# A change to a kernel

A Trainium2 kernel in raw Bass. Each change is traced through the code before it is run; then its result is given, and at the end why.

## The inputs

From the reference program:

~~~python
D_MODEL = 1024
BATCH = 1
SEQ = 256
DEPTH = 2
GRID_W = 64
CTX_LEN = 256
N_HEADS = 8
Q_LORA = 256
KV_LORA = 128
QK_NOPE = 64
QK_ROPE = 32
V_HEAD = 64
ATT_WIDTH = N_HEADS * V_HEAD
ATT_SCALE = (QK_NOPE + QK_ROPE) ** -0.5
ROPE_BASE = 10000.0
Q_BLOCK = 128
FOURIER_WIDTH = 256
POOL_WINDOWS = (2, 4, 8, 16)
POOL_GROUP = 64
POOL_WIDTH = POOL_GROUP * len(POOL_WINDOWS)
N_BRANCH = 3
IN_WIDTH = Q_LORA + KV_LORA + QK_ROPE + FOURIER_WIDTH + POOL_WIDTH + N_BRANCH * D_MODEL
SPLITS = (Q_LORA, Q_LORA + KV_LORA, Q_LORA + KV_LORA + QK_ROPE,
          Q_LORA + KV_LORA + QK_ROPE + FOURIER_WIDTH,
          Q_LORA + KV_LORA + QK_ROPE + FOURIER_WIDTH + POOL_WIDTH)
PEER_HEADS = 8
N_KEYS = 128
N_EXPERTS = N_KEYS * N_KEYS
PEER_QDIM = 256
PEER_TOPK = 16
TOKEN_BLOCK = 128
EPS = 1e-6
N_A_LAYERS = DEPTH // 2
N_B_LAYERS = DEPTH - N_A_LAYERS
D_FF = ((8 * D_MODEL // 3) + 127) // 128 * 128
CONV_WIDTH = 31
HEAD_DIM = 128
N_HEADS_2 = D_MODEL // HEAD_DIM
def setup_inputs(seed=0):
    out = dict(first_inputs(seed))
    for name, value in second_inputs(seed + 1).items():
        if name != "x":
            out[name + "_2"] = value
    return out
def setup_inputs(seed=0):
    import zlib
    import numpy as np
    out = dict(_drawn_inputs(seed))
    spreads = {}
    factors = {'norm1_g': 4.396,
     'norm2_g': 3.109,
     'b_gate': 8.0,
     'q_norm_g': 8.0,
     'kv_norm_g': 8.0,
     'pool_scale': 5.797,
     'ffn_norm_post_2': 3.587,
     'mix_norm_pre_2': 2.995,
     'mix_norm_post_2': 2.841,
     'kv_norm_2': 4.578}
    for name, (base, spread) in spreads.items():
        noise = np.random.default_rng([zlib.crc32(name.encode()), seed]).standard_normal(out[name].shape)
        drawn = base * np.exp(spread * noise) if base else spread * noise
        out[name] = __import__('jax').numpy.asarray(drawn.astype(out[name].dtype))
    for name, factor in factors.items():
        out[name] = (out[name] * factor).astype(out[name].dtype)
    return out
~~~

## The kernel

This version passes the check below. Parts that the changes do not touch are left out, as marked.

~~~python
from contextlib import ExitStack
import numpy as np
import concourse.bass as bass
from concourse import mybir
P = 128
D = 1024
KT = D // P
TOK = 256
TT = TOK // P
EPS = 1e-6
H = 8
NOPE, ROPE, VH = 64, 32, 64
# ... lines 13 to 18 left out
KEYS = 128
TOP = 16
NEG = -3.0e38
GROUP = 8
GROUPS = P // GROUP
# ... lines 24 to 27 left out
DIAGS = 8
# ... lines 29 to 34 left out
RUNS = {"c0": (1, 0), "x0": (0, 0), "x1": (0, 1), "c1": (1, 1)}
GATHERS = [(r, t) for r in ("x0", "c0", "x1") for t in range(TT)]
# ... lines 37 to 43 stand in the diff
    return [[("zF", r, 0)], [("zF", r, 1)], [("four", r, 0), ("q", r, 0)], [("four", r, 1), ("q", r, 1)], [("q", r, 2)], [("q", r, 3)]]
def heads(r):
# ... lines 46 to 270 left out
    wide, slots, last, used = first_chunks(), [], {}, {}
# ... lines 272 to 274 left out
        last[s], used[s] = n, used.get(s, 0) + 1
    return slots
def build(nc, A, out):
    f32, i32, u32, f32r = mybir.dt.float32, mybir.dt.int32, mybir.dt.uint32, mybir.dt.float32r
# ... lines 279 to 281 left out
    def sb(name, shape, dt=f32):
        t = ctx.enter_context(nc.sbuf_tensor(name, shape, dt))
        offset[name] = nc.sbuf_base - 4 * int(np.prod(shape[1:]))
        return t
# ... lines 286 to 288 left out
    def sem(name):
        return ctx.enter_context(nc.semaphore(name))
    with ctx:
# ... lines 292 to 298 left out
        mb = sb("mb", [P, D])
        wring = sb("wring", [P, SLOTS, SLOT_W])
        rows = sb("rows", [P, GROUP, D])
        zA = [sb("zA_in", [P, TT, WA]), sb("zA_ctx", [P, TT, WA])]
        kvmem = sb("kvmem", [P, H * 2 * TOK + 2 * TT * H * VH])
        kT = kvmem[:, 0:H * 2 * TOK].rearrange("p (h n) -> p h n", h=H)
        vv = kvmem[:, H * 2 * TOK:].rearrange("p (k n) -> p k n", n=H * VH)
        YT = sb("YT", [P, 512])
        ypT = sb("ypT", [P, 512])
        ident = sb("ident", [P, P])
# ... lines 309 to 314 stand in the diff
        hbg = sb("hbg", [P, 2, 24])
        ss = sb("ss", [P, 8])
        nwt = sb("nwt", [P, 8])
        nwi = sb("nwi", [P, 8], i32)
        minus_half = sb("minus_half", [P, 2])
        a8 = sb("a8", [P, GROUP])
        g1 = sb("g1", [P, GROUP])
        g2 = sb("g2", [P, GROUP])
# ... lines 323 to 328 stand in the diff
        idown = [sb(f"idown{n}", [P, GROUP], u32) for n in range(2)]
        iup = [sb(f"iup{n}", [P, GROUP], u32) for n in range(2)]
        U = sb("shared", [P, 10240])
# ... lines 332 to 365 left out
        fa, fb, ia, ib = (part(P) for _ in range(4))
# ... lines 367 to 422 left out
        attT_2 = part_of("attT_hi", "shared", 0, KT, TOK), part_of("attT_lo", "shared", 2 * KT * TOK + 6 * TOK, KT, TOK)
        dist = rows[:, 3, 512:1024].rearrange("p (t n) -> p t n", t=TT)
# ... lines 425 to 430 stand in the diff
        up_sum = ps[:, 4:6, :].rearrange("p b n -> p (b n)")
        h_ps = ps[:, 6:8, :].rearrange("p b n -> p (b n)")
        mm_done = sem("mm_done")
        bank_free = [sem(f"bank_free{b}") for b in range(8)]
        mark = {n: sem(n) for n in MARKS}
        chunk_in = [sem(f"chunk_in{n}") for n in range(SLOTS + ROW_SLOTS)]
        row_in = [sem(f"row_in{n}") for n in range(GROUP)]
        var_ready, rs_ready, half_set = sem("var_ready"), sem("rs_ready"), sem("half_set")
        ld_const, ld_x, ld_c, ld_gain, ld_keys, ld_mrow = (sem(n) for n in ("ld_const", "ld_x", "ld_c", "ld_gain", "ld_keys", "ld_mrow"))
        gain_used = sem("gain_used")
        dve_step, act_step = sem("dve_step"), sem("act_step")
        silu_t, silu_c = sem("silu_t"), sem("silu_c")
        down_done, upp_done, h_copied = sem("down_done"), sem("upp_done"), sem("h_copied")
# ... lines 444 to 450 stand in the diff
        chunk2_in = [sem(f"chunk2_in{n}") for n in range(SLOTS2)]
        hi_ready, lo_ready = sem("hi_ready"), sem("lo_ready")
        hT2_hi, att2_hi = sem("hT2_hi"), sem("att2_hi")
        gate_th, gu_step = sem("gate_th"), sem("gu_step")
        hid_ready, tap_ready, conv_h, conv_th, conv_u, conv_y, ln_d, ln_v, ln_z, ln_t, ln_s = (sem(n) for n in (
            "hid_ready", "tap_ready", "conv_h", "conv_th", "conv_u", "conv_y", "ln_d", "ln_v", "ln_z", "ln_t", "ln_s"))
        s2_ready, e2_ready, p2_ready = sem("s2_ready"), sem("e2_ready"), sem("p2_ready")
        out_done = sem("out_done")
        mm_at, job_bank, job_use, taken_at = {}, {}, {}, {}
# ... lines 460 to 465 left out
        def at_mark(eng, name, run, n):
            eng.wait_ge(mark[name], mark_base(name, run) + n)
        def at_mm(eng, key):
            eng.wait_ge(mm_done, mm_at[key])
            return ps[:, job_bank[key], :]
        def at_evac(eng, key):
            eng.wait_ge(bank_free[job_bank[key]], job_use[key])
        def release(ins, key):
            ins.then_inc(bank_free[job_bank[key]], 1)
        def taken(eng, run, banks):
            for b in banks:
                eng.wait_ge(bank_free[b], taken_at[run if run == "x1" else "x0", b])
        def norm_mark(run, k, n):
            firsts = {"c0": 0, "x0": 1, "x1": 4, "c1": 5}
            return (firsts[run] if k == 0 else {"x0": 2, "c0": 3, "x1": 6}[run]) * 2 + n
        def s_key(run, i, t):
# ... lines 482 to 490 stand in the diff
            lo, hi = max(n0, 2), min(n1, GROUPS - 1)
            for n in range(n0, min(n1, 2)):
                body(n)
            if hi - lo > 1:
                with eng.Fori(lo, hi) as n:
                    body(n)
            elif hi - lo == 1:
                body(lo)
            if n1 == GROUPS and n0 < GROUPS:
                body(GROUPS - 1)
        block = ctx.enter_context(nc.Block())
        @block.tensor
        def _(pe):
            count = [0]
# ... lines 505 to 513 stand in the diff
                job_bank[key], job_use[key] = b, uses[b]
                return ps[:, b, :]
            def ended(ins, key):
                count[0] += 1
                ins.then_inc(mm_done, 1)
# ... lines 519 to 528 left out
            def bcast(key, run, j, half):
                s, l = RUNS[run]
                cc = 2 * j + half
                at_evac(pe, ("mod", l, cc))
                qd, a = 32 * (cc % 4), cc // 4
# ... lines 534 to 540 stand in the diff
                a, pair = divmod(cc, 4)
                if pair == 0:
                    if uses[UPB]:
                        pe.wait_ge(bank_free[UPB], uses[UPB])
                    uses[UPB] += 1
                for k in (2 * pair, 2 * pair + 1):
                    w = chunk()
                    for n in range(4):
                        qd = 32 * n
# ... lines 550 to 696 left out
            def att(run, i):
# ... lines 698 to 715 left out
                if i >= 2:
                    hh = i - 2
                    for t in range(TT):
# ... lines 719 to 724 stand in the diff
                        last = pe.matmul(pv[po:po + VH, 0:TOK], vv[:, k, hh * VH:(hh + 1) * VH], pT[:, k, :],
                                         start=(k == 0), stop=(k == nk - 1), tile_position=(0, po))
# ... lines 727 to 732 stand in the diff
                        at_mark(pe, "pn", run, 2 * hh + t + 1)
                        if t == 0 or nk == 4:
                            b = job(pT_key(run, hh, t))
                        at_ = t * TOK if nk == 2 else 0
                        for k in range(nk):
                            last = pe.transpose(b[:, at_ + k * P:at_ + (k + 1) * P], pr[:, hh % 2, t, k * P:(k + 1) * P], ident[:, :])
# ... lines 739 to 783 left out
            def pq(run, c):
                if c == 0:
                    hT_ready()
                if c == 1:
                    pe.wait_ge(ld_keys, 16 * (["x0", "c0", "x1"].index(run) + 1))
# ... lines 789 to 805 left out
                if c < 8:
                    queries(c)
# ... lines 808 to 817 stand in the diff
                    if first and js[0] == 0 and G:
                        pe.wait_ge(sum_read, G)
                    for j in js:
                        s = HALF + j % HALF
                        pe.wait_ge(row_in[s], 32 * g + 16 * (32 * G + j // HALF + 1))
                        pe.wait_ge(diag_ready, 8 * g + (P * G + j + 1))
                        for half in range(2):
                            ins = pe.matmul(ps[:, UPB + half, :], diag[:, j % DIAGS, :], rows[:, s, half * 512:(half + 1) * 512],
                                            start=(first and j == 0), stop=(last and j == GROUP - 1), skip_group_check=True)
                        ins.then_inc(upp_done, 1)
                def group(n, stages_a=(), stages_b=()):
                    if not is_group(n, 0):
                        up(n - 1, range(HALF), first=is_group(n, 1))
                    elif G in JOINED:
                        up(GROUPS - 1, range(HALF), G=G - 1)
                    run_stages(stages_a)
                    if not is_group(n, 0):
                        up(n - 1, range(HALF, GROUP))
                    elif G in JOINED:
                        up(GROUPS - 1, range(HALF, GROUP), last=True, G=G - 1)
                    run_stages(stages_b)
# ... lines 839 to 842 left out
                else:
                    groups(pe, n0, n1, group)
                if n1 == GROUPS and G + 1 not in JOINED:
                    up(GROUPS - 1, range(GROUP), last=True)
            def gather(run, t, n0, n1, beside_a, beside_b):
                if run == "x1":
# ... lines 849 to 854 stand in the diff
                        pe.wait_ge(sum_read, G)
# ... lines 856 to 876 stand in the diff
                    bcast(("bf", run, t, half), run, 5, half)
            def fin(run, t):
# ... lines 879 to 884 left out
            def job2(key, wide=False):
                banks, r = (WIDE, "w") if wide else (ROT2, "a")
# ... lines 887 to 924 left out
            def gu(tag):
                hT2_ready(tag)
                n0, m0, use0, r0 = chunk2_no[0], count[0], list(uses), rots["a"]
# ... lines 928 to 1059 left out
            def qkv():
                for name, gi in (("k2", 0), ("v2", 0), ("q2", 1)):
                    hT2_ready("at", gi)
                    src = (hkT_2, hT_2)[gi]
# ... lines 1064 to 1109 left out
            def run_stages(stages):
                for name, *args in stages:
                    if name in program:
                        program[name](*args)
# ... lines 1114 to 1117 left out
        def _(act):
            own = [0]
            def alone(ins):
                own[0] += 1
                ins.then_inc(act_step, 1)
                act.wait_ge(act_step, own[0])
            def copy(dst, src, key, scale=None):
                release(act.activation(dst, src, ACT.Copy) if scale is None else act.activation(dst, src, ACT.Copy, scale=scale), key)
# ... lines 1126 to 1132 stand in the diff
                if k:
                    at_mark(act, "resid", run, 4)
# ... lines 1135 to 1185 left out
            def four(run, step):
# ... lines 1187 to 1195 left out
                for pair in range(2):
                    last = act.activation(ypT[:, pair * TOK:(pair + 1) * TOK], b[:, pair * TOK:(pair + 1) * TOK], ACT.Copy,
                                          scale=vecs[:, 29 * l + 3 + pair:29 * l + 4 + pair])
# ... lines 1199 to 1251 left out
            def gpre(run, dp, j):
# ... lines 1253 to 1257 left out
                dst = pair_of(gate_at(run, dp, j))
# ... lines 1259 to 1285 left out
            def tokens(G):
# ... lines 1287 to 1294 left out
                for half in range(2):
                    cols = slice(half * 512, (half + 1) * 512)
                    act.activation(h_ps[:, cols], h[RUNS[run][0]][:, t, cols], ACT.Copy).then_inc(h_copied, 1)
            def take(run):
# ... lines 1299 to 1305 stand in the diff
                            act.wait_ge(upp_done, 8 * g + (P * G - DIAGS + j + 1))
                        act.activation(diag[:, j % DIAGS, :], ident[:, :], ACT.Copy, scale=act8[:, j:j + 1]).then_inc(diag_ready, 1)
                def tanh(g):
                    act.wait_ge(gelu_in, g + (GROUPS * G + 1))
                    act.activation(th8[:, :], g2[:, :], ACT.Tanh, scale=GELU_C).then_inc(gelu_th, 1)
# ... lines 1311 to 1361 left out
            def gu(tag):
                m0, r0, n0 = gu_base[tag]
# ... lines 1364 to 1457 left out
            def run_stages(stages):
                for name, *args in stages:
                    if name in program:
                        program[name](*args)
            run_stages(ORDER + ORDER2)
        @block.vector
        def _(dve):
            own = [0]
            def v(ins):
                own[0] += 1
                ins.then_inc(dve_step, 1)
# ... lines 1469 to 1479 left out
            def tail_rsqrt(at_, t, width, factor=1.0):
                c = factor / width
                dve.wait_ge(ss2, SS2_AT[at_] + 1)
                v(dve.tensor_scalar(nwt[:, 4 + t:5 + t], ss[:, 2 * t:2 * t + 1], c, factor * EPS, ALU.mult, ALU.add))
                dve.wait_ge(ss2, SS2_AT[at_] + 2)
                dve.scalar_tensor_tensor(nwt[:, 6 + t:7 + t], ss[:, 2 * t + 1:2 * t + 2], c, nwt[:, 4 + t:5 + t], ALU.mult, ALU.add).then_inc(var_ready, 1)
                tails[0] += 1
            def first_rsqrt(at_):
                dve.wait_ge(ss2, SS2_AT[at_] + 2)
# ... lines 1489 to 1495 stand in the diff
                dve.tensor_scalar(cvec[:, :, :], cth[:, :, :], 0.5, None, ALU.mult).then_inc(silu_c, 1)
            def mod(l, cc):
# ... lines 1498 to 1501 left out
                for c in range(cc - 3, cc + 1):
                    key = ("mod", l, c)
                    b = at_mm(dve, key)
                    qd, a = 32 * (c % 4), c // 4
                    m = mrows[l][qd:qd + 2, a, :]
                    ins = dve.tensor_tensor(m, m, b[qd:qd + 2, :], ALU.add)
# ... lines 1508 to 1512 left out
            def norm(run, k):
# ... lines 1514 to 1525 left out
                for t in range(TT):
                    ins = dve.scalar_tensor_tensor(h[s][:, t, :], x[s][:, t, :], ss[:, 6 + t:7 + t], amul[:, :], ALU.mult, ALU.mult)
# ... lines 1528 to 1646 left out
            def top16(val, ind, src):
                v(dve.max(val[:, 0:8], src))
                dve.max_index(ind[:, 0:8], val[:, 0:8], src)
# ... lines 1650 to 1655 stand in the diff
                    at_evac(dve, ("sc", run, k))
                    for i in (2 * k, 2 * k + 1):
                        top16(sv[:, i, :], si[:, i, :], s_sb[:, t, i * KEYS:(i + 1) * KEYS])
# ... lines 1659 to 1679 left out
                for which, f, i_ in ((0, fa, ia), (1, fb, ib))[part_:part_ + 1]:
                    v(dve.tensor_tensor(e3, f[:, cols].unsqueeze(2).broadcast_to([P, heads_ * TOP, TOP]), iota[:, :].unsqueeze(1).broadcast_to([P, heads_ * TOP, TOP]), ALU.is_equal))
                    v(dve.tensor_tensor(e4, e4, sf4[:, hs, which, :].unsqueeze(2).broadcast_to([P, heads_, TOP, TOP]), ALU.mult))
                    v(dve.tensor_reduce(i_[:, cols], e3, axis=AX.X, op=ALU.add))
                if part_ == 0:
# ... lines 1685 to 1690 stand in the diff
                dve.tensor_tensor(gates[t][:, cols].rearrange("p (h k) -> p h k", k=TOP), te[:, hs, :],
                                  tsum[:, hs].unsqueeze(2).broadcast_to([P, heads_, TOP]), ALU.mult).then_inc(mark["route"], 1)
                at_mark(dve, "route", run, no)
            def by_turns(run, t, n0, n1, beside_a, beside_b):
                s = RUNS[run][0]
                G = GATHER_NO[run, t]
                def down(g, js, first=False):
                    if first and js[0] == 0:
                        dve.wait_ge(h_copied, 2 * G + 2)
                    for j in js:
                        s = j % HALF
                        dve.wait_ge(row_in[s], 32 * g + 16 * (32 * G + j // HALF + 1))
                        dve.tensor_tensor_reduce(out=rows[:, s, :], in0=rows[:, s, :], in1=h_ps, scale=1.0, scalar=0.0,
                                                 op0=ALU.mult, op1=ALU.add, accum_out=a8[:, j:j + 1]).then_inc(down_done, 1)
                def gelu(g):
                    base = 3 * GROUPS * G
                    dve.wait_ge(down_done, 8 * g + (P * G + GROUP))
                    dve.tensor_tensor(g1[:, :], a8[:, :], a8[:, :], ALU.mult).then_inc(gelu_step, 1)
                    dve.wait_ge(gelu_step, 3 * g + (base + 1))
                    dve.tensor_scalar(g1[:, :], g1[:, :], GELU_A, 1.0, ALU.mult, ALU.add).then_inc(gelu_step, 1)
                    dve.wait_ge(gelu_step, 3 * g + (base + 2))
                    dve.tensor_tensor(g2[:, :], g1[:, :], a8[:, :], ALU.mult).then_inc(gelu_in, 1)
                def act_of(g, first=False):
                    base = 3 * GROUPS * G
                    dve.wait_ge(gelu_th, g + (GROUPS * G + 1))
                    dve.scalar_tensor_tensor(g1[:, :], th8[:, :], 1.0, a8[:, :], ALU.add, ALU.mult).then_inc(gelu_step, 1)
# ... lines 1717 to 1719 left out
                    gt = gates[t][:, 0:GROUP] if first else gates[t][:, bass.ds(g * GROUP, GROUP)]
                    dve.tensor_tensor(act8[:, :], g1[:, :], gt, ALU.mult).then_inc(act_ready, 1)
                    dve.wait_ge(act_ready, g + (GROUPS * G + 1))
                def group(n, stages_a=(), stages_b=()):
                    first = is_group(n, 0)
                    down(n, range(HALF), first)
                    run_stages(stages_a)
                    down(n, range(HALF, GROUP), first)
                    gelu(n)
                    act_of(n, first)
                    if first and G in JOINED:
                        sum_of(*GATHERS[G - 1])
                        residual(*GATHERS[G - 1])
                    run_stages(stages_b)
# ... lines 1734 to 1737 left out
            def gather(run, t, n0, n1, beside_a, beside_b):
# ... lines 1739 to 1743 left out
                def down(g, first=False):
                    if first:
                        dve.wait_ge(h_copied, 2 * G + 2)
                    for j in range(GROUP):
                        if is_group(g, 1) and j == SUM_AT and G in JOINED:
                            sum_of(*GATHERS[G - 1])
                        dve.wait_ge(row_in[j], 16 if first and not G else 32 * g + 16 * (32 * G))
                        dve.tensor_tensor_reduce(out=rows[:, j, :], in0=rows[:, j, :], in1=h_ps, scale=1.0, scalar=0.0,
                                                 op0=ALU.mult, op1=ALU.add, accum_out=a8[:, j:j + 1]).then_inc(down_done, 1)
                    if is_group(g, 1) and G in JOINED:
                        residual(*GATHERS[G - 1])
                    base = 3 * GROUPS * G
                    dve.wait_ge(down_done, 8 * g + (P * G + GROUP))
                    dve.tensor_tensor(g1[:, :], a8[:, :], a8[:, :], ALU.mult).then_inc(gelu_step, 1)
                    dve.wait_ge(gelu_step, 3 * g + (base + 1))
                    dve.tensor_scalar(g1[:, :], g1[:, :], GELU_A, 1.0, ALU.mult, ALU.add).then_inc(gelu_step, 1)
                    dve.wait_ge(gelu_step, 3 * g + (base + 2))
                    dve.tensor_tensor(g2[:, :], g1[:, :], a8[:, :], ALU.mult).then_inc(gelu_in, 1)
                def act_of(g, first=False):
                    base = 3 * GROUPS * G
# ... lines 1764 to 1804 stand in the diff
                    groups(dve, n0, n1, group)
            def sum_of(run, t):
                G = GATHER_NO[run, t]
# ... lines 1808 to 1815 stand in the diff
                dve.tensor_tensor(x[s][:, t, :], x[s][:, t, :], mb[:, :], ALU.add).then_inc(mark["fin"], 1)
                at_mark(dve, "fin", run, t + 1)
            def fin(run, t):
# ... lines 1819 to 1822 left out
                if run == "x1" and t == TT - 1:
                    for half in range(2):
                        at_evac(dve, ("bf", run, t, half))
                    dve.wait_ge(upp_done, P * (G + 1))
                    for half in range(2):
                        cols = slice(half * 512, (half + 1) * 512)
                        v(dve.tensor_tensor(mb[:, cols], up_sum[:, cols], mb[:, cols], ALU.mult))
                        dve.tensor_tensor(x[s][:, t, cols], x[s][:, t, cols], mb[:, cols], ALU.add).then_inc((fin_half, mark["fin"])[half], 1)
                else:
                    sum_of(run, t)
# ... lines 1833 to 1839 stand in the diff
                    gains[0] += 1
                    dve.wait_ge(ld_gain, 16 * gains[0])
                    first_rsqrt(("final", t))
                else:
                    tail_rsqrt(("final", t), t, D)
# ... lines 1845 to 1881 left out
            def hT2(tag, t):
                for gi, (hi, lo) in enumerate([hkT_2, hT_2] if tag == "at" else [hT_2]):
                    for a in range(2):
# ... lines 1885 to 1887 left out
                        at_ = np.s_[:, 4 * a:4 * a + 4, t * P:(t + 1) * P]
                        b = at_mm(dve, key).rearrange("p (j n) -> p j n", j=4)
                        release(dve.tensor_tensor(lo[at_], b, hi[at_].bitcast(f32), ALU.subtract), key)
            def gu(tag):
                m0, r0, n0 = gu_base[tag]
                done = FT * int(tag[1])
                def tile(b, j, kt, no):
                    fixed = isinstance(kt, int)
                    g, u = ps[:, b, 0:TOK], ps[:, b, TOK:2 * TOK]
                    dst = [m[:, kt, :] if fixed else m[:, bass.ds(kt, 1), :].rearrange("p a n -> p (a n)") for m in hid_2]
                    dve.wait_ge(gate_th, no + 1)
                    dve.scalar_tensor_tensor(ft2[:, j, :], fth[:, j, :], 1.0, g, ALU.add, ALU.mult).then_inc(gu_step, 1)
                    dve.wait_ge(gu_step, 2 * no + 1)
                    dve.tensor_tensor(ft2[:, j, :], ft2[:, j, :], u, ALU.mult).then_inc(bank_free[b], 1)
                    return dst
# ... lines 1903 to 2012 left out
            def biased(hh):
# ... lines 2014 to 2018 left out
                at_ = []
# ... lines 2020 to 2029 left out
            def moba():
# ... lines 2031 to 2034 left out
                for hh in range(H2):
                    if hh + 2 < H2:
                        biased(hh + 2)
                    at_ = []
# ... lines 2039 to 2044 left out
                    for t in range(TT):
                        c = 2 * (hh % 4) + t
                        dve.wait_ge(dve_step, at_[t])
# ... lines 2048 to 2056 left out
            def run_stages(stages):
                for name, *args in stages:
                    if name in program:
                        program[name](*args)
            run_stages(ORDER + ORDER2)
# ... lines 2062 to 2068 stand in the diff
            gains, n = [0], [0]
            def chunks(k):
                for _ in range(k):
# ... lines 2072 to 2076 left out
                    name, at_, width = plan[c]
                    sp.dma_start(ring[s][:, 0:width], A[name][at_] if at_ else A[name]).then_inc(chunk_in[s], 16)
            def load_gain(vec):
# ... lines 2080 to 2082 left out
                sp.dma_start(gain[:, :], vec.unsqueeze(0).broadcast_to([P, D])).then_inc(ld_gain, 16)
# ... lines 2084 to 2087 left out
            for name, *args in STAGES:
                if name == "mod" and args == [1, 0]:
                    sp.dma_start(mrows[1][:, :, :], A["bmod"][1]).then_inc(ld_mrow, 16)
# ... lines 2091 to 2115 left out
            def chunks2_to(target):
                while n2[0] < min(target, len(plan_2)):
# ... lines 2118 to 2120 left out
                    name, at_ = plan_2[c]
                    sp.dma_start(W2[c % SLOTS2], A[name][at_]).then_inc(chunk2_in[c % SLOTS2], 16)
            def pre_gain(n):
                if n < len(BLOCKS):
                    tag = BLOCKS[n]
                    sp.wait_ge(pre_used, n) if n > 1 else sp.wait_ge(x2, X2_AT["final", 1] + 2)
                    src = A["ffn_pre"][int(tag[1])] if tag[0] == "f" else A["mix_pre"][0] if tag == "cv" else A["kv_norm"]
# ... lines 2128 to 2182 left out
        def _(pool):
# ... lines 2184 to 2193 left out
                def offsets(dst, g, of=idx[t], ranked=None):
                    if ranked:
                        at_mark(pool, "route", run, set_mark(t, ranked))
                    src = of[:, g * GROUP:(g + 1) * GROUP] if isinstance(g, int) else of[:, bass.ds(g * GROUP, GROUP)]
                    pool.tensor_copy(dst[:, :], src).then_inc(idx_copied, 1)
                def down(g, par, j):
                    if G > 4 or not isinstance(g, int) or 8 * g + j >= HALF:
                        pool.wait_ge(down_done, 8 * g + (P * G + j + 1 - HALF))
                    fetch(A["peer_down"], idown[par][:, j:j + 1], j % HALF)
# ... lines 2203 to 2206 left out
                def group(n, par, ahead=True, ranked=None):
                    pool.wait_ge(idx_copied, 2 * n + (2 * GROUPS * G + 1))
                    for j in range(GROUP):
                        down(n, par, j)
                        if is_group(n, 0):
                            up(GROUPS - 1, 1 - par, j, G - 1)
                        else:
                            up(n - 1, 1 - par, j)
                        if j == HALF and ahead:
                            offsets(iup[par], n)
                            offsets(idown[1 - par], n + 1, ranked=ranked)
# ... lines 2218 to 2256 left out
            def gather(run, t):
# ... lines 2258 to 2264 left out
                def fetch(table, offs, j):
                    pool.sem_inc(slot_ok, 1)
                    pool.indirect_dma_start(out=rows[:, j, :], out_offset=None, in_=table,
                                            in_offset=bass.IndirectOffsetOnAxis(ap=offs[:, j:j + 1], axis=0)).then_inc(row_in[j], 16)
                def offsets(dst, g, of=idx[t], ranked=None):
                    if ranked:
                        at_mark(pool, "route", run, set_mark(t, ranked))
                    src = of[:, g * GROUP:(g + 1) * GROUP] if isinstance(g, int) else of[:, bass.ds(g * GROUP, GROUP)]
                    pool.tensor_copy(dst[:, :], src).then_inc(idx_copied, 1)
                def down(g, par, ahead=None):
                    for j in range(GROUP):
                        if G == 0 and is_group(g, 1):
# ... lines 2277 to 2286 stand in the diff
                        if j == 0 and ahead:
                            offsets(*ahead)
                def up(g, par, last=False, ahead=None, G=G):
# ... lines 2290 to 2296 stand in the diff
                            pool.wait_ge(idx_copied, 2 * g + (2 * GROUPS * G + (2 if last else 3)))
                        fetch(A["peer_up"], iup[par], j)
# ... lines 2299 to 2315 stand in the diff
                        pair(m)
                else:
# ... lines 2318 to 2321 left out
                offsets(idown[0], GROUPS // 2)
                with pool.Fori(GROUPS // 4, GROUPS // 2 - 1) as m:
# ... lines 2324 to 2330 stand in the diff
            pool.memset(minus_half[:, :], -0.5).then_inc(half_set, 1)
            pool.wait_ge(half_set, 1)
# ... lines 2333 to 2339 left out
    return np.stack([np.stack([tiles(w, k0, nk, c0, nc) for k0 in range(0, w.shape[0] // P, nk)]) for c0 in range(0, w.shape[1], nc)])
# ... lines 2341 to 2343 left out
def constants():
# ... lines 2345 to 2353 left out
    half = ROPE // 2
# ... lines 2355 to 2358 left out
    for qd in range(4):
        for s in range(2):
            sel[32 * qd + s, s] = 1
    return {
# ... lines 2363 to 2368 stand in the diff
    cols = lambda v: v.reshape(-1, P).T
    bmod = np.zeros((2, P, 3, 512), np.float32)
# ... lines 2371 to 2379 left out
    vecs = [np.concatenate([cols(i["kv_norm_g"][l]), cols(i["q_norm_g"][l]), cols(i["pool_scale"][l]), cols(i["b_gate"][l])], 1) for l in range(2)]
# ... lines 2381 to 2411 left out
def kernel(**inputs):
# ... lines 2413 to 2416 left out
    A = {name[3:]: nc.dram_tensor(name, a.shape, mybir.dt.from_np(a.dtype), kind="ExternalInput").ap() for name, a in arrays.items()}
# ... lines 2418 to 2421 left out
~~~

## The check

Each version is built for the chip and then run in the instruction-level simulator with its race detector on. The run must end, and the outputs must be finite and agree with the reference within bounds. A version can fail by a data race, a semaphore race, a deadlock, NaN or inf, wrong values, a read of memory that it has not written, or a refusal by the build. The simulator fills memory that was never written with NaN and refuses most reads of bytes that still belong to an earlier tile. The race detector takes semaphore waits and drains, with what follows from them, as order. Queue order serves between TensorE's matmuls and transposes, except in the row-tile case below; on another engine it does not order a compute instruction's write after an earlier compute instruction's read, whatever the distance. It also counts as data races, when nothing orders them, two engines on one PSUM bank and 32-partition quadrant, reads included; two matmuls from different row tiles of one tiling mode into one bank and quadrant; and two Pool instructions in which different Q7 cores both read or both write the same 16 partitions, the cores being counted from each operand's start partition. A wait on an engine's compute instruction covers its earlier compute instructions. Most reads of SBUF or PSUM bytes last written under another tensor's name are refused, padding included.

## Change 1, to the kernel above

~~~diff
--- before.py
+++ after.py
@@ -37,7 +37,8 @@
 GATHER_NO = {g: n for n, g in enumerate(GATHERS)}
 JOINED = (1, 2, 3, 5)
 SUM_AT = 6
-SPLIT = (1, 3)
+QUAD = 32
+QUADS = P // QUAD
 def keys_stages(r):
     return [("norm", r, 0), ("hT", r, 0), ("zA", r, 0), ("zA", r, 1)] + [("kv", r, k) for k in range(4)]
 def branches(r):
@@ -309,6 +310,8 @@
         sel = sb("sel", [P, 2, P])
         rope = sb("rope", [P, TT, 32])
         iota = sb("iota", [P, TOP])
+        quad = sb("quad", [P, QUADS + QUAD])
+        quad_of, quad_id = quad[:, 0:QUADS], quad[:, QUADS:]
         cvec = sb("cvec", [P, KT, 2])
         cth = sb("cth", [P, KT, 2])
         vecs = sb("vecs", [P, 58])
@@ -323,6 +326,10 @@
         th8 = sb("th8", [P, GROUP])
         act8 = sb("act8", [P, GROUP])
         diag = sb("diag", [P, DIAGS, P])
+        quad_w = diag[:, 0:2, :].rearrange("p a n -> p (a n)").rearrange("p (j m) -> p j m", j=GROUP)
+        idx_moved = [diag[:, 4 + t, :].bitcast(u32) for t in range(TT)]
+        act_masked = sb("act_masked", [P, QUADS * GROUP])
+        act_moved = sb("act_moved", [P, GROUP])
         nmax, rsum, rinv = (sb(n, [P, 8]) for n in ("nmax", "rsum", "rinv"))
         idx = [sb(f"idx{t}", [P, P], u32) for t in range(TT)]
         gates = [sb(f"gates{t}", [P, P]) for t in range(TT)]
@@ -425,6 +432,7 @@
         ps = ctx.enter_context(nc.psum_tensor("ps", [P, 8, 512], f32))
         ROT = [0, 1, 2, 3, 5, 6, 7]
         ROT_GATHER = [0, 1, 2, 3]
+        MOVE = 3
         ROT2, WIDE = [0, 1, 2, 3], [4, 5, 6, 7]
         UPB = 4
         TAKEN = [4, 5, 6, 7]
@@ -444,7 +452,7 @@
         idx_copied, gelu_step, gelu_in, gelu_th, act_ready, diag_ready = (sem(n) for n in (
             "idx_copied", "gelu_step", "gelu_in", "gelu_th", "act_ready", "diag_ready"))
         slot_ok, exp_half, sum_read = sem("slot_ok"), sem("exp_half"), sem("sum_read")
-        low_done = sem("low_done")
+        act_made, act_sent, act_copied = sem("act_made"), sem("act_sent"), sem("act_copied")
         ss2, x2, h2m, ld_vec2, ones_set = (sem(n) for n in ("ss2", "x2", "h2m", "ld_vec2", "ones_set"))
         first_in, pre_in, second_in, post_in = (sem(n) for n in ("first_in", "pre_in", "second_in", "post_in"))
         pre_used, post_used, fin_half = sem("pre_used"), sem("post_used"), sem("fin_half")
@@ -482,9 +490,6 @@
             return ("s", run, i, t) if RUNS[run][0] == 0 else ("s", run, i)
         def pT_key(run, i, t):
             return ("pT", run, i, t) if RUNS[run][0] == 0 else ("pT", run, i)
-        def low_wait(eng, G, g, n):
-            if G in SPLIT:
-                eng.wait_ge(low_done, 8 * g + (P * SPLIT.index(G) + n))
         def is_group(n, which):
             return isinstance(n, int) and n == which
         def groups(eng, n0, n1, body):
@@ -505,9 +510,13 @@
             rot = [0]
             banks = [ROT]
             chunk_no = [0]
+            open_bank = [None]
             def job(key):
-                b = banks[0][rot[0] % len(banks[0])]
-                rot[0] += 1
+                while True:
+                    b = banks[0][rot[0] % len(banks[0])]
+                    rot[0] += 1
+                    if b != open_bank[0]:
+                        break
                 if uses[b]:
                     pe.wait_ge(bank_free[b], uses[b])
                 uses[b] += 1
@@ -534,7 +543,7 @@
                 ended(pe.matmul(job(key), sel[qd:qd + 2, s, :], mrows[l][qd:qd + 2, a, :], start=True, stop=True,
                                 tile_position=(qd, 0)), key)
             def start():
-                pe.wait_ge(ld_const, 16 * 6)
+                pe.wait_ge(ld_const, 16 * 7)
             def mod(l, cc):
                 if l + cc == 0:
                     pe.wait_ge(silu_c, 1)
@@ -719,6 +728,7 @@
                         at_evac(pe, pT_key(run, hh, t))
                     if hh % 2 == 0:
                         job(("pv", run, hh // 2))
+                        open_bank[0] = job_bank["pv", run, hh // 2]
                     pv = ps[:, job_bank["pv", run, hh // 2], :]
                     po = 64 * (hh % 2)
                     for k in range(nk):
@@ -727,6 +737,7 @@
                     ended(last, ("pvh", run, hh))
                     if hh % 2:
                         mm_at["pv", run, hh // 2] = count[0]
+                        open_bank[0] = None
                 if 1 <= i <= H:
                     hh = i - 1
                     for t in range(TT):
@@ -808,10 +819,10 @@
                 if c:
                     scores(c - 1)
             def take(run):
-                for b in TAKEN:
+                for b in TAKEN if run == "x1" else [MOVE] + TAKEN:
                     taken_at[run, b] = uses[b]
                     uses[b] += 1
-                banks[0] = ROT_GATHER
+                banks[0] = ROT_GATHER if run == "x1" else [b for b in ROT_GATHER if b != MOVE]
             def by_turns(run, t, n0, n1, beside_a, beside_b):
                 G = GATHER_NO[run, t]
                 def up(g, js, first=False, last=False, G=G):
@@ -849,6 +860,12 @@
                     by_turns(run, t, n0, n1, beside_a, beside_b)
                     return
                 G = GATHER_NO[run, t]
+                def move(g, G=G):
+                    pe.wait_ge(act_ready, g + (GROUPS * G + 1))
+                    for i in range(QUADS):
+                        ins = pe.matmul(ps[QUAD * i:QUAD * (i + 1), MOVE, 0:GROUP], quad_id, act_masked[:, GROUP * i:GROUP * (i + 1)],
+                                        start=True, stop=True, tile_position=(0, QUAD * i), skip_group_check=True)
+                    ins.then_inc(act_sent, 1)
                 def up(g, first=False, last=False, G=G):
                     pos_ = 31 if last and G + 1 not in JOINED else 2 * g + 2
                     if first and G:
@@ -856,21 +873,31 @@
                     for j in range(GROUP):
                         pe.wait_ge(row_in[j], 16 * (32 * G + 1) + 16 * pos_)
                         pe.wait_ge(diag_ready, 8 * g + (P * G + j + 1))
-                        for half in range(1 if G in SPLIT else 2):
-                            ins = pe.matmul(ps[:, UPB + half, :], diag[:, j % DIAGS, :], rows[:, j, half * 512:(half + 1) * 512],
-                                            start=(first and j == 0), stop=(last and j == GROUP - 1), skip_group_check=True)
+                        for half in range(2):
+                            qd = QUAD * ((j + 2 * half) % QUADS)
+                            ins = pe.matmul(ps[qd:qd + QUAD, UPB + half, :], quad_w[:, j, :], rows[:, j, half * 512:(half + 1) * 512],
+                                            start=(first and j < QUADS), stop=(last and j >= GROUP - QUADS), tile_position=(0, qd), skip_group_check=True)
                         ins.then_inc(upp_done, 1)
-                run_stages(beside_a)
-                if n0 <= 1 < n1 and G in (0, 4):
-                    taken(pe, run, TAKEN[0:2])
-                def group(n):
+                if n0 <= 1 < n1 and G == 0:
+                    taken(pe, run, [MOVE] + TAKEN[0:2])
+                def group(n, stages_a=()):
                     if not is_group(n, 0):
+                        move(n - 1)
+                        run_stages(stages_a)
                         up(n - 1, first=is_group(n, 1))
                     elif G in JOINED:
+                        move(GROUPS - 1, G - 1)
+                        run_stages(stages_a)
                         up(GROUPS - 1, last=True, G=G - 1)
-                groups(pe, n0, n1, group)
+                    else:
+                        run_stages(stages_a)
+                if beside_a or beside_b:
+                    group(n0, beside_a)
+                else:
+                    groups(pe, n0, n1, group)
                 run_stages(beside_b)
                 if n1 == GROUPS and G + 1 not in JOINED:
+                    move(GROUPS - 1)
                     up(GROUPS - 1, last=True)
             def fb(run, t):
                 for half in range(2):
@@ -1126,7 +1153,7 @@
             def squares(src, n, scratch):
                 return act.activation(scratch, src, ACT.Square, accum_out=ss[:, n:n + 1])
             def start():
-                act.wait_ge(ld_const, 16 * 6)
+                act.wait_ge(ld_const, 16 * 7)
                 act.activation(cth[:, :, :], cvec[:, :, :], ACT.Tanh, scale=0.5).then_inc(silu_t, 1)
             def norm(run, k):
                 s = RUNS[run][0]
@@ -1299,7 +1326,18 @@
                 tokens(GATHER_NO[run, 0])
             def gather(run, t, n0, n1, beside_a, beside_b):
                 G = GATHER_NO[run, t]
+                def quad_weights(g):
+                    act.wait_ge(act_sent, g + (GROUPS * G + 1))
+                    act.activation(act_moved[:, :], ps[:, MOVE, 0:GROUP], ACT.Copy).then_inc(act_copied, 1)
+                    act.wait_ge(act_copied, g + (GROUPS * G + 1))
+                    for j in range(GROUP):
+                        if not (G == 0 and is_group(g, 0)):
+                            act.wait_ge(upp_done, 8 * g + (P * G - GROUP + j + 1))
+                        act.activation(quad_w[:, j, :], quad_id, ACT.Copy, scale=act_moved[:, j:j + 1]).then_inc(diag_ready, 1)
                 def diags(g):
+                    if run != "x1":
+                        quad_weights(g)
+                        return
                     act.wait_ge(act_ready, g + (GROUPS * G + 1))
                     for j in range(GROUP):
                         if not (isinstance(g, int) and g == 0 and j < DIAGS and G == 0):
@@ -1489,7 +1527,7 @@
                 v(dve.tensor_tensor(nwt[:, 4:5], ss[:, 0:1], ss[:, 1:2], ALU.add))
                 rsqrt(ss[:, 6:7], nwt[:, 4:5], 1, D)
             def start():
-                dve.wait_ge(ld_const, 16 * 6)
+                dve.wait_ge(ld_const, 16 * 7)
                 v(dve.tensor_scalar(hbg[:, :, :], vecs[:, :].rearrange("p (l n) -> p l n", l=2)[:, :, 5:29], 0.5, None, ALU.mult))
                 dve.wait_ge(silu_t, 1)
                 v(dve.scalar_tensor_tensor(cth[:, :, :], cth[:, :, :], 1.0, cvec[:, :, :], ALU.add, ALU.mult))
@@ -1650,6 +1688,12 @@
                 v(dve.match_replace(src, val[:, 0:8], src, NEG))
                 v(dve.max(val[:, 8:16], src))
                 v(dve.max_index(ind[:, 8:16], val[:, 8:16], src))
+            def moved_rows(t, of, l, cols):
+                for i in range(QUADS):
+                    for j in range(QUADS):
+                        src = of[QUAD * j:QUAD * (j + 1), cols].rearrange("p (s i) -> p s i", i=QUADS)[:, :, i]
+                        dst = idx_moved[t][QUAD * i:QUAD * (i + 1), cols].rearrange("p (s j) -> p s j", j=QUADS)[:, :, j]
+                        dve.tensor_scalar(dst, src, float(l * KEYS * KEYS), None, ALU.add)
             def route(run, t, k, part_):
                 l = RUNS[run][1]
                 if k < 8 and part_ == 0:
@@ -1685,6 +1729,8 @@
                     return
                 v(dve.scalar_tensor_tensor(ia[:, cols], ia[:, cols], float(KEYS), ib[:, cols], ALU.mult, ALU.add))
                 v(dve.tensor_scalar(idx[t][:, cols], ia[:, cols], float(l * KEYS * KEYS), None, ALU.add))
+                if run != "x1":
+                    moved_rows(t, ia, l, cols)
                 at_mark(dve, "tope", run, no)
                 v(dve.tensor_reduce(tsum[:, hs], te[:, hs, :], axis=AX.X, op=ALU.add))
                 v(dve.reciprocal(tsum[:, hs], tsum[:, hs]))
@@ -1764,41 +1810,21 @@
                     dve.wait_ge(gelu_th, g + (GROUPS * G + 1))
                     dve.scalar_tensor_tensor(g1[:, :], th8[:, :], 1.0, a8[:, :], ALU.add, ALU.mult).then_inc(gelu_step, 1)
                     dve.wait_ge(gelu_step, 3 * g + (base + 3))
+                    gt = gates[t][:, 0:GROUP] if first else gates[t][:, bass.ds(g * GROUP, GROUP)]
+                    dve.tensor_tensor(act8[:, :], g1[:, :], gt, ALU.mult).then_inc(act_made, 1)
+                    dve.wait_ge(act_made, g + (GROUPS * G + 1))
                     if G or not first:
-                        dve.wait_ge(diag_ready, 8 * g + P * G)
-                    gt = gates[t][:, 0:GROUP] if first else gates[t][:, bass.ds(g * GROUP, GROUP)]
-                    dve.tensor_tensor(act8[:, :], g1[:, :], gt, ALU.mult).then_inc(act_ready, 1)
-                    dve.wait_ge(act_ready, g + (GROUPS * G + 1))
-                def low_last():
-                    base = P * SPLIT.index(G)
-                    for j in range(GROUP):
-                        dve.wait_ge(row_in[j], 512 * (G + 1))
-                        dve.wait_ge(low_done, 8 * (GROUPS - 1) + base + j)
-                        dve.scalar_tensor_tensor(ps[:, UPB + 1, :], rows[:, j, 512:D], act8[:, j:j + 1], ps[:, UPB + 1, :],
-                                                 ALU.mult, ALU.add).then_inc(low_done, 1)
-                def low(g, first=False, G=G):
-                    low_sum = ps[:, UPB + 1, :]
-                    base = P * SPLIT.index(G)
-                    for j in range(GROUP):
-                        dve.wait_ge(row_in[j], 32 * g + 16 * (32 * G + 3))
-                        row, weight = rows[:, j, 512:D], act8[:, j:j + 1]
-                        if first and j == 0:
-                            dve.tensor_scalar(low_sum, row, weight, None, ALU.mult).then_inc(low_done, 1)
-                            continue
-                        dve.wait_ge(low_done, 8 * g + (base + j))
-                        dve.scalar_tensor_tensor(low_sum, row, weight, low_sum, ALU.mult, ALU.add).then_inc(low_done, 1)
+                        dve.wait_ge(act_sent, g + GROUPS * G)
+                    sent = act8.rearrange("p (s i) -> p i s", i=QUADS).unsqueeze(3).broadcast_to([P, QUADS, GROUP // QUADS, QUADS])
+                    mask = quad_of.unsqueeze(1).unsqueeze(1).broadcast_to([P, QUADS, GROUP // QUADS, QUADS])
+                    masked = act_masked.rearrange("p (i s j) -> p i s j", i=QUADS, j=QUADS)
+                    dve.tensor_tensor(masked, sent, mask, ALU.mult).then_inc(act_ready, 1)
                 def group(n, stages_a=(), stages_b=()):
                     first = is_group(n, 0)
                     down(n, first)
                     run_stages(stages_a)
-                    if first and G - 1 in SPLIT:
-                        low(GROUPS - 1, G=G - 1)
-                    if not first and G in SPLIT:
-                        low(n - 1, is_group(n, 1))
                     act_of(n, first)
                     run_stages(stages_b)
-                    if G in SPLIT and G + 1 not in JOINED and is_group(n, GROUPS - 1):
-                        low_last()
                 if beside_a or beside_b:
                     group(n0, beside_a, beside_b)
                 else:
@@ -1808,8 +1834,14 @@
                 for half in range(2):
                     at_evac(dve, ("bf", run, t, half))
                 dve.wait_ge(upp_done, P * (G + 1))
-                low_wait(dve, G, 0, P)
-                dve.tensor_tensor(mb[:, :], up_sum, mb[:, :], ALU.mult).then_inc(sum_read, 1)
+                if run == "x1":
+                    dve.tensor_tensor(mb[:, :], up_sum, mb[:, :], ALU.mult).then_inc(sum_read, 1)
+                    return
+                dve.tensor_tensor(mb[:, 0:512], ps[:, UPB, :], mb[:, 0:512], ALU.mult)
+                for at_ in (0, 2 * QUAD):
+                    here, there = slice(at_, at_ + 2 * QUAD), slice(2 * QUAD - at_, 4 * QUAD - at_)
+                    ins = dve.tensor_tensor(mb[here, 512:D], ps[there, UPB + 1, :], mb[here, 512:D], ALU.mult)
+                ins.then_inc(sum_read, 1)
             def residual(run, t):
                 s = RUNS[run][0]
                 dve.wait_ge(sum_read, GATHER_NO[run, t] + 1)
@@ -1833,7 +1865,7 @@
                     residual(run, t)
                 at_mark(dve, "fin", run, t + 1)
                 if run != "x0" and t == TT - 1:
-                    for b in TAKEN:
+                    for b in TAKEN if run == "x1" else [MOVE] + TAKEN:
                         dve.sem_inc(bank_free[b], 1)
             def final(t):
                 if t == 0:
@@ -2062,7 +2094,7 @@
         @block.sync
         def _(sp):
             for dst, src in ((cvec[:, :, :], A["cvec"]), (ident[:, :], A["ident"]), (sel[:, :, :], A["sel"]), (rope[:, :, :], A["rope"]),
-                             (iota[:, :], A["iota"]), (vecs[:, :], A["vecs"])):
+                             (iota[:, :], A["iota"]), (vecs[:, :], A["vecs"]), (quad[:, :], A["quad"])):
                 sp.dma_start(dst, src).then_inc(ld_const, 16)
             sp.dma_start(x[1][:, :, :], A["ctx"].rearrange("(t p) d -> p t d", p=P)).then_inc(ld_c, 16)
             sp.dma_start(mrows[0][:, :, :], A["bmod"][0]).then_inc(ld_mrow, 16)
@@ -2277,10 +2309,6 @@
                             pool.wait_ge(down_done, j + 1)
                         elif G or not is_group(g, 0):
                             pool.wait_ge(upp_done, 8 * g + (P * G - 2 * GROUP + j + 1))
-                            if isinstance(g, int) and g < 2:
-                                low_wait(pool, G - 1, g, P - 2 * GROUP + j + 1)
-                            else:
-                                low_wait(pool, G, g, j + 1 - 2 * GROUP)
                         if j == 0:
                             pool.wait_ge(idx_copied, 2 * g + (2 * GROUPS * G + (1 if G == 0 and is_group(g, 0) else 0)))
                         fetch(A["peer_down"], idown[par], j)
@@ -2290,7 +2318,6 @@
                     for j in range(GROUP):
                         if last:
                             pool.wait_ge(upp_done, 8 * g + (P * G - GROUP + j + 1))
-                            low_wait(pool, G, g, j + 1 - GROUP)
                         else:
                             pool.wait_ge(down_done, 8 * g + (P * G + GROUP + j + 1))
                         if j == 0:
@@ -2299,17 +2326,17 @@
                         if j == 0 and ahead:
                             offsets(*ahead)
                 def pair(m, until=True, ranked=None):
-                    down(m * 2, 0, ahead=(iup[1], m * 2 - 1))
+                    down(m * 2, 0, ahead=(iup[1], m * 2 - 1, idx_moved[t]))
                     up(m * 2 - 1, 1, ahead=(idown[1], m * 2 + 1))
-                    down(m * 2 + 1, 1, ahead=(iup[0], m * 2))
+                    down(m * 2 + 1, 1, ahead=(iup[0], m * 2, idx_moved[t]))
                     up(m * 2, 0, ahead=(idown[0], m * 2 + 2, idx[t], ranked) if until else None)
                 offsets(idown[0], 0)
                 if G in JOINED:
-                    down(0, 0, (iup[1], GROUPS - 1, idx[GATHERS[G - 1][1]]))
+                    down(0, 0, (iup[1], GROUPS - 1, idx_moved[GATHERS[G - 1][1]]))
                     up(GROUPS - 1, 1, ahead=(idown[1], 1), G=G - 1)
                 else:
                     down(0, 0, (idown[1], 1))
-                down(1, 1, (iup[0], 0))
+                down(1, 1, (iup[0], 0, idx_moved[t]))
                 up(0, 0, ahead=(idown[0], 2, idx[t], None if t else 1))
                 if t:
                     with pool.Fori(1, GROUPS // 4 - 1) as m:
@@ -2324,7 +2351,7 @@
                     pair(m)
                 pair(GROUPS // 2 - 1, False)
                 if G + 1 not in JOINED:
-                    offsets(iup[1], GROUPS - 1)
+                    offsets(iup[1], GROUPS - 1, idx_moved[t])
                     up(GROUPS - 1, 1, True)
             for run, t in GATHERS:
                 gather(run, t)
@@ -2363,6 +2390,7 @@
         "dft": tiles(dft, 0, 2, 0, 768), "poolm": pool.reshape(4, 2, P, TOK).transpose(2, 1, 0, 3).reshape(P, -1),
         "rope": rope.reshape(TT, P, 32).transpose(1, 0, 2), "sel": sel, "ident": np.eye(P, dtype=np.float32),
         "dist": np.where(n[:, None] >= n[None, :], n[:, None] - n[None, :], 1e33).astype(np.float32).reshape(TT, P, TOK).transpose(1, 0, 2),
+        "quad": np.concatenate([np.repeat(np.eye(QUADS), QUAD, 0), np.tile(np.eye(QUAD), (QUADS, 1))], 1),
         "iota": np.tile(np.arange(TOP, dtype=np.float32), (P, 1)),
     }
 def layout(i):
~~~

### Trace

1. Hunks in order.
- `SPLIT` gives way to `QUAD`=32 and `QUADS`=4.
- New SBUF: `quad` [128,36], `act_masked` [128,32], `act_moved` [128,8]. `quad_w` lies over `diag` rows 0-1, `idx_moved[t]` over rows 4-5.
- PSUM bank 3 becomes `MOVE`.
- `low_done` and `low_wait` go; `act_made`, `act_sent`, `act_copied` come.
- `job` skips `open_bank`, which `pv` sets and clears.
- `ld_const` waits rise from 96 to 112.
- `take` also takes bank 3 outside x1, leaving banks 0-2 to rotate.
- PE gather: `move`, column-tiled `up`, stages placed after `move`.
- ACT: `quad_weights`. DVE: `moved_rows`, masked activations, no `low`, split `sum_of`, release of bank 3.
- SP loads `quad`; Pool reads `idx_moved` for up rows; constants gain `quad`.

2. Algebra. `moved_rows` puts token (quadrant j, lane r), slot 4s+i, at partition 32i+r, column 4s+j. `masked` holds act8[p,4s+i]·quad_of[p,j] at column 8i+4s+j. `move` for i contracts with `quad_id`, so partition 32i+r, column 4s+j receives the activation of token (j,r), slot 4s+i. That matches the fetched row. `up` column j, K=128, M=32, sums the four slots into token quadrant j%4: the same value.

3. Is the second half misplaced? `qd = QUAD * ((j + 2 * half) % QUADS)` sends token quadrant 0 to PSUM quadrant 2. `sum_of` multiplies `mb[0:64]` with `ps[64:128]`, then the reverse, which undoes the turn. The start flag holds for j=0..3: each quadrant of each bank is started exactly once (half 0: 0,1,2,3; half 1: 2,3,0,1). Trips j=4..7 accumulate. The Trainium skill's PSUM page says on trn2 the written bits are cleared per bank and quadrant, so one quadrant's start does not clear another's. All are one row tile with K=128, so no row-tile pair arises.

4. Does `act_masked` get overwritten under PE? DVE waits `act_sent` at g+16G before writing: G=0,g=1 waits 1, meaning move(0); G=1,g=0 waits 16, meaning move(15) of G=0, issued in PE's group 0 of G=1. That move needs `act_ready` 16, already given, so there is no cycle.

5. Is `act8` rewritten while the masked product reads it? The `diag_ready` wait is gone. Between them DVE waits `down_done` for the next group's own downs, issued after the product; a wait on an engine's compute instruction covers its earlier compute instructions. The next masked read follows `act_made`, 1 per group, 64 in all. x1 keeps its count on `act_ready`, which still goes up once per group.

6. Bank 3 and `act_moved`. PE move(g) could overwrite bank 3 before ACT copied g-1. PE's up(g-1) stands before move(g) and waits `diag_ready` 8(g-1)+8 within G; ACT gives those after `act_copied`. The same chain orders the new write of `act_moved` after ACT's earlier scale reads, through `act_sent`. Each `quad_w[:, j]` write waits `upp_done` 8g+128G-7+j, the previous read of that column.

7. x1 writes `diag` rows 0-7. Row 0 holds four `quad_w` columns, yet ACT waits only for `upp_done` 505 at j=0. Can PE still read columns 1-3? ACT also waits `act_ready` of G=4, from DVE after c0's `sum_of`, which waits `upp_done` 512. Rows 4-5: Pool's last `idx_moved` copy is waited by `idx_copied` before the last up fetches, which those 512 cover.

8. `idx_moved` supply. It is written in the route call beside `idx`, before the `mark["route"]` increment, and Pool's down offsets wait on that mark ahead of the matching up offsets. Rewriting `ia` follows the closing `at_mark(dve, "route", ...)`, which covers the copies. Name stays `diag`. The c0 rewrite falls in the same calls as `idx`'s.

9. Removed `low` waits. Their object was DVE reading row columns 512-1023. Now PE reads both halves before `upp_done`, and Pool's `upp_done` waits remain, so row slots are covered.

10. Operand legality. `moved_rows` has one SBUF input of 32 partitions at 0/32/64/96. `sum_of` has one PSUM and one SBUF input at 0 or 64; the vector page's quadrant rule concerns two SBUF inputs. The masked product has three free dims, like the `e4` product. `act8.rearrange` is called on the handle rather than on a slice; the printed lines do not settle whether that differs. `quad` is built by `np.concatenate` over float64 eyes, while `ident` and `iota` name float32; any cast would stand in lines left out.

11. Bank accounting. `take` adds a use of bank 3; the c0, t=1 fin increments `bank_free[3]` once; x1 neither takes nor releases it. The first move happens in group 1 of G=0, after `taken(pe, run, [MOVE] + ...)`. Dropping G=4 there touches nothing, since x1 returns through `by_turns`.

12. Three rotating banks. For a two-block attention, jobs run s0:0, s1:1, pT0:2, s2:0, pv0:1, pT1:2, s3:0; `pv` closes at i=3, then pT2 takes bank 1 after the pv evacuation. `open_bank` keeps a job off an unfinished pv bank. Whether the evacuations come in a compatible order on ACT and DVE stands in lines left out.

13. ACT order. `quad_weights(g)` waits for move(g), which PE issues at the head of group g+1, after `run_stages(beside_b)` of group g. Should ACT run its weights before its own beside_b evacuations, PE and ACT would wait on each other. ACT's group body is left out; no printed line shows that order. Moving `move` ahead of `stages_a` closes the like cycle with the next group's first stages.

14. Weighing. The data mapping, counts and reuse orders close on printed lines. The riskiest new access is bank 3's rewrite by `move`, closed by `pe.wait_ge(diag_ready, 8 * g + (P * G + j + 1))` in the preceding `up`. What remains is a possible hang from ACT's unseen stage order or three banks, and the dtype of `quad`. Neither follows from what is printed, so the forecast is a pass, with a deadlock as the leading alternative.

Verdict before the run: it passes the check (chance of passing: 64 in 100).

### Result

The version passed the check. It also gave the right result on a Trainium2 chip.

## Why change 1 passed

A near version deadlocked:

~~~text
DeadlockException: Deadlock detected!
simulate(): machine quiescent with 13 timeline(s) still parked — deadlock:
  Core 0: ACT waits for DVE, DVE waits for PE, PE waits for ACT.
  The program has branches, so an instruction said to be still to come may never run.
  Core 0: ACT is stuck at I-11825 (EventSemaphore, just before kernel.py:1252): nmax (Sem114) is 22 and must be >= 24. DVE I-16628 (TensorReduce, kernel.py:1618) would add 2, but comes 1 instruction after I-16627, where DVE is stuck; 20 more instructions would add to it.
[cut]
~~~

From that version to this one:

~~~diff
--- before.py
+++ after.py
@@ -511,7 +511,11 @@
             banks = [ROT]
             chunk_no = [0]
+            open_bank = [None]
             def job(key):
-                b = banks[0][rot[0] % len(banks[0])]
-                rot[0] += 1
+                while True:
+                    b = banks[0][rot[0] % len(banks[0])]
+                    rot[0] += 1
+                    if b != open_bank[0]:
+                        break
                 if uses[b]:
                     pe.wait_ge(bank_free[b], uses[b])
@@ -725,4 +729,5 @@
                     if hh % 2 == 0:
                         job(("pv", run, hh // 2))
+                        open_bank[0] = job_bank["pv", run, hh // 2]
                     pv = ps[:, job_bank["pv", run, hh // 2], :]
                     po = 64 * (hh % 2)
@@ -733,4 +738,5 @@
                     if hh % 2:
                         mm_at["pv", run, hh // 2] = count[0]
+                        open_bank[0] = None
                 if 1 <= i <= H:
                     hh = i - 1
~~~

The easiest place to break is the bank rotation. `take` now removes `MOVE` outside x1, so `ROT_GATHER` shrinks from banks 0 to 3 to banks 0 to 2. A `pv` bank is taken at an even `hh` and released only after the odd `hh` has filled its other half in the next `att` step. Any job issued between the two may rotate onto that bank. It then waits in `pe.wait_ge(bank_free[b], uses[b])` for an evacuation that cannot come, because the second half stands later on the same PE queue.

`if b != open_bank[0]:` prevents this: the bank is recorded when `pv` is taken and cleared at odd `hh`. That rule comes from the code.

The near version differs only in these lines. Its message shows the cycle: ACT waits for DVE, DVE for PE, PE for ACT, with `nmax` at 22 where 24 is needed. The added lines change nothing unless a job would take an open `pv` bank, so the near version had such a job. The part of the message shown does not print PE's wait; likely that job was a score job, so DVE's reduction and ACT's work behind it stopped. The two-block attention alone puts only `pT` and the next `s` between, so the third job likely came from a stage in left-out lists. The kernel before the change passed without this rule, with four rotating banks beside the gathers.

The trace in hindsight. The forecast was right. Step 12 decided it: `open_bank` keeps a job off an unfinished `pv` bank. Its listed order (`s3:0`, `pv0:1`) shows no collision by itself, so it did not show why the lines are needed, and step 14 called the `MOVE` rewrite the riskiest new access, though it kept three banks as a possible hang. The result settles the doubts of step 10 (`act8.rearrange`, the dtype of `quad`), step 12 (evacuation order with three banks) and step 13 (ACT's group order); all three rested on what is not printed.

To carry over. When a change takes a bank out of a rotation, count the jobs that can be issued between the first and last write of a bank held open across steps, interleaved stages included, and check that none can rotate onto it.
